# A change to a kernel

A Trainium2 kernel in raw Bass. Each change is traced through the code before it is run; then its result is given, and at the end why.

## The inputs

From the reference program:

~~~python
D_MODEL = 1024
BATCH = 1
SEQ = 256
DEPTH = 2
GRID_W = 64
CTX_LEN = 256
N_EVEN = (DEPTH + 1) // 2
N_ODD = DEPTH // 2
HEAD_DIM = 64
ATTN_HEADS = 8
KV_HEADS = 2
GQA_GROUP = ATTN_HEADS // KV_HEADS
WINDOW = 128
ATTN_BLOCK = 128
ROPE_BASE = 10000.0
GMLP_GROUPS = 8
GMLP_DIM = 64
CHUNK = 128
Q_W = ATTN_HEADS * HEAD_DIM
KV_W = KV_HEADS * HEAD_DIM
A_W = GMLP_GROUPS * GMLP_DIM
IN_W = Q_W + 2 * KV_W + 2 * A_W
MIX_W = Q_W + A_W
POOL_WINDOWS = (2, 4, 8, 16)
POOL_GROUPS = 4
POOL_DIM = D_MODEL // POOL_GROUPS
PEER_HEADS = 8
PEER_NKEYS = 128
PEER_EXPERTS = PEER_NKEYS * PEER_NKEYS
PEER_TOPK = 16
PEER_DKEY = 256
PEER_DHALF = PEER_DKEY // 2
PEER_BLOCK = 128
N_MOD = 6
EPS = 1e-6
DEPTH_2 = 1
NSA_HEADS = 8
NSA_KV_GROUPS = 2
NSA_HEADS_PER_GROUP = NSA_HEADS // NSA_KV_GROUPS
NSA_HEAD_DIM = 64
CMP_BLOCK = 32
CMP_STRIDE = 16
CMP_RATIO = CMP_BLOCK // CMP_STRIDE
CMP_HIDDEN = 256
SLC_BLOCK = 64
SLC_TOPK = 16
WINDOW_2 = 512
Q_BLOCK = 128
GLA_HEADS = 4
GLA_KEY_DIM = 64
def setup_inputs(seed=0):
    out = dict(first_inputs(seed))
    for name, value in second_inputs(seed + 1).items():
        if name != "x":
            out[name + "_2"] = value
    return out
def setup_inputs(seed=0):
    import zlib
    import numpy as np
    out = dict(_drawn_inputs(seed))
    spreads = {}
    factors = {'attn_sink': 8.0,
     'gmlp_b_s': 3.473,
     'pool_scale': 3.291,
     'cmp_pos_k_2': 64.0,
     'cmp_b1_k_2': 64.0,
     'cmp_b2_k_2': 64.0,
     'cmp_pos_v_2': 31.231,
     'cmp_b1_v_2': 28.04,
     'cmp_b2_v_2': 28.212,
     'gla_norm_g_2': 7.335,
     'b_grp_2': 28.96,
     'b_exp_2': 14.339,
     'g_final_2': 8.439,
     'cmp_w1_k_2': 3.696,
     'cmp_w2_k_2': 3.507,
     'g_ffn_2': 4.641}
    for name, (base, spread) in spreads.items():
        noise = np.random.default_rng([zlib.crc32(name.encode()), seed]).standard_normal(out[name].shape)
        drawn = base * np.exp(spread * noise) if base else spread * noise
        out[name] = __import__('jax').numpy.asarray(drawn.astype(out[name].dtype))
    for name, factor in factors.items():
        out[name] = (out[name] * factor).astype(out[name].dtype)
    return out
~~~

## The kernel

This version passes the check below. Parts that the changes do not touch are left out, as marked.

~~~python
from contextlib import ExitStack
import concourse.bass as bass
import numpy as np
from concourse import mybir
F32 = mybir.dt.float32
U32 = mybir.dt.uint32
I32 = mybir.dt.int32
ALU = mybir.AluOpType
ACT = mybir.ActivationFunctionType
AX = mybir.AxisListType.X
P = 128
T = 256
NT = T // P
D = 1024
KT = D // P
# ... lines 16 to 18 left out
RING = 4
# ... lines 20 to 22 left out
HEAD = 16
# ... lines 24 to 37 left out
COL_AT, COL_W = offsets([
    ("c", 8), ("cctx", 8), ("b_a", 2), ("bs", 8), ("posk", 16), ("posv", 16), ("wsT", 1024), ("keysT", 512),
    ("w2k", 128), ("w2v", 128), ("wr", 288), ("wa2", 256)])
ROW_AT, ROW_W = offsets([
# ... lines 42 to 48 left out
FIRST = (0, 2, 1, 3)
# ... lines 50 to 63 left out
    return sum(NT if name in TILED else 1 for name in earlier) + (t if tag in TILED else 0) + 1
def query_no(l, s):
    return 9 * l + s + 2
def normed(tag, n):
    return NT * NORMS.index(tag) + n
def turned(tag, n):
    return 4 * TURNS.index(tag) + n
# ... lines 71 to 85 stand in the diff
    return GROUPS * l + (n - GSLOTS) // PER + 1
# ... lines 87 to 89 left out
def shape_constants():
# ... lines 91 to 108 left out
    row, col = (t // 64).astype(np.float32), (t % 64).astype(np.float32)
# ... lines 110 to 138 left out
def program(nc, a, out):
    ctx = ExitStack()
    with ctx:
# ... lines 142 to 147 left out
        S = Sems()
        const = sb("const", [P, CONST_W])
        cols = sb("cols", [P, COL_W])
        rows = sb("rows", [P, ROW_W])
# ... lines 152 to 155 left out
        hT = sb("hT", [P, KT, T])
# ... lines 157 to 160 left out
        bank = [ctx.enter_context(nc.psum_tensor(f"bank{i}", [P, 512], F32)) for i in range(8)]
# ... lines 162 to 186 left out
        ones = cst("ones")
        band = cst("band").rearrange("p (k g t) -> p k g t", k=NT, g=4)
        wsT = col("wsT").rearrange("p (g q) -> p g q", g=8)
        keysT = col("keysT").rearrange("p (l s n) -> p l s n", l=2, s=2)
        wr = col("wr").rearrange("p (k n) -> p k n", k=KT)
        cv = Carve(0)
# ... lines 193 to 200 stand in the diff
        qk = m1(NT, 640)
# ... lines 202 to 210 left out
        tmp1 = m1(NT * 320)
# ... lines 212 to 222 stand in the diff
        G_arena = pe_(4, 2 * D)
# ... lines 224 to 228 left out
        qb = pe_(4, 4, P)
        gx = qb.rearrange("p a b c -> p (a b c)")[:, 0:D].rearrange("p (a b) -> p a b", a=2)
        s16 = [pe_(16, P), gvec[:, :, :].rearrange("p a b -> p (a b)").rearrange("p (a b) -> p a b", b=P)]
# ... lines 232 to 251 left out
        def dealt(name, c, k=KT):
            chunks = DEALT[name]
            at = k * sum(n for _, n in chunks[:c])
            return a[name][:, at:at + k * chunks[c][1]].rearrange("p (k n) -> p k n", k=k)
        loads, slots, freed, wat = [], [], [], {}
        turn = list(range(RING))
        def enter(load, used, k=None):
            turn.append(turn.pop(0 if k is None else turn.index(k)))
            slots.append(turn[-1])
            loads.append(load)
            freed.append(used)
        def stream(tag, aps, used, places=None):
            wat[tag] = len(loads)
            for c, ap in enumerate(aps):
                enter(ap, used(c), places and places[c])
        lent = {}
        def lend(l):
# ... lines 269 to 271 left out
            for k in lent[l]:
                turn.remove(k)
        def regain(l, at):
            turn[at:at] = lent[l]
# ... lines 276 to 294 stand in the diff
        stream("w1k", [dealt("cmp_w1_k_2", 0, 16)], lambda c: ("hid", 1))
        stream("w1v", [dealt("cmp_w1_v_2", 0, 16)], lambda c: ("hid", 2))
        stream("in2_fill", [dealt("w_in_2", c) for c in Z_ORDER[3:8]], lambda i: ("pin2", 2 * i + 8))
        stream("nsa", [dealt("w_proj_nsa_2", 0, 4)], lambda c: ("branch", 4))
        stream("in2_last", [dealt("w_in_2", c) for c in Z_ORDER[8:10]], lambda i: ("pin2", 2 * i + 18))
# ... lines 300 to 309 stand in the diff
                if i >= first:
                    return wat[tag] + i - first
        def slot(i):
            _, k, n = loads[i].shape
            return ring[:, slots[i], 0:k * n].rearrange("p (k n) -> p k n", k=k)
        w_landed = [S[f"w_landed{i}"] for i in range(RING)]
        def wait_weight(eng, i):
            eng.wait_ge(w_landed[slots[i]], 16 * sum(loads[j] is not None and slots[j] == slots[i] for j in range(i + 1)))
# ... lines 318 to 402 left out
        def flat(ap):
            return ap.rearrange("p a b -> p (a b)")
        block = ctx.enter_context(nc.Block())
        @block.sync
        def _(sp):
# ... lines 408 to 417 stand in the diff
                sp.dma_start(gvec[:, i % 2, :], a["gains"][i:i + 1, :].to_broadcast([P, D])).then_inc(g_landed[i % 2], 16)
            def load_weight(i):
                earlier = [j for j in range(i) if slots[j] == slots[i]]
                if earlier:
                    sem, value = freed[earlier[-1]]
                    sp.wait_ge(S[sem], value)
                sp.dma_start(slot(i), loads[i]).then_inc(w_landed[slots[i]], 16)
            def load_weights(tag, n):
                for i in range(wat[tag], wat[tag] + n):
                    load_weight(i)
# ... lines 428 to 436 left out
            sp.dma_start(ctxn, a["ctx"].rearrange("(t p) d -> p t d", p=P)).then_inc(S["in_ctx"], 16)
            load_weight(wat["in1"])
            load_weight(wat["in1"] + 1)
# ... lines 440 to 484 stand in the diff
            load_weights("in2_fill", 5)
            load_weights("nsa", 1)
# ... lines 487 to 491 left out
            sp.wait_ge(S["x_mix"], NT * 3)
# ... lines 493 to 504 left out
        def _(pool):
            for l in range(2):
                for n in range(PICKS * NT):
# ... lines 508 to 512 left out
                    elif n % (2 * HEAD) == 0:
                        pool.wait_ge(S["idx_ready"], 9 * l + n // (2 * HEAD) + 2)
# ... lines 515 to 522 stand in the diff
                        out=gslot(l, n), out_offset=None, in_=a["experts"],
# ... lines 524 to 526 left out
        def _(act_):
# ... lines 528 to 549 left out
            def transposes_out(tag, dst=hT):
                for g in range(4):
# ... lines 552 to 565 stand in the diff
            root_table()
            def first_out(i):
                act_.wait_ge(S["modp"], i + 1)
                act_.activation(mparts[:, i], bank[i % 2][:, :], ACT.Copy).then_inc(S["modp_ev"], 1)
                act_.wait_ge(S["mod"], i + 1)
                c = FIRST[i]
                act_.activation(flat(mod)[:, 512 * c:512 * c + 512], bank[2 + i % 2][:, :], ACT.Copy).then_inc(S["mod_ev"], 1)
# ... lines 573 to 643 left out
            def peer(l):
                tag = f"t2_{l}"
                def enter(t):
                    act_.wait_ge(S["x_mix"], NT * l + t + 1)
                    tile_sum(x, h, t)
                    tile_root(f"n2_{l}", t)
                def turned_out(g):
                    act_.wait_ge(S["turned"], turned(tag, g + 1))
                    act_.activation(hT[:, 4 * (g % 2):4 * (g % 2) + 4, P * (g // 2):P * (g // 2) + P],
                                    bank[g][:, :].rearrange("p (k t) -> p k t", k=4), ACT.Copy).then_inc(S["turned_ev"], 1)
                def query_out(s):
                    act_.wait_ge(S["pq"], query_no(l, s))
                    act_.activation(flat(qb[:, s % 4]), bank[4 + s % 2][:, :], ACT.Copy).then_inc(S["pq_ev"], 1)
                def head_out(hh):
                    act_.wait_ge(S["pq"], 9 * l + hh + 1)
# ... lines 659 to 668 stand in the diff
                def gate_out(m, head=1):
# ... lines 670 to 672 left out
                    act_.activation(part, part, ACT.Exp).then_inc(S["gate_exp"], 1)
# ... lines 674 to 687 stand in the diff
                    act_.wait_ge(S["down_used"], GROUPS * l + j + 1)
# ... lines 689 to 699 left out
                for j in range(GROUPS):
# ... lines 701 to 704 left out
                    if j - 3 in QUERIED:
                        score_out(QUERIED[j - 3])
                    if j == 4:
# ... lines 708 to 718 stand in the diff
                    if l == 0 and (g, i) == (13, 0):
# ... lines 720 to 878 left out
        def _(v):
            link = Chain(v, S["dve_chain"])
            def bc(ap, axis, n):
                ap = ap.unsqueeze(axis)
                shape = list(ap.shape)
                shape[axis] = n
                return ap.to_broadcast(shape)
# ... lines 886 to 906 left out
            def add_tile(t, banks, gain, tag, done):
                for c in range(2):
                    v.wait_ge(S[tag], 2 * t + c + 1)
                    part = x[:, t, 512 * c:512 * c + 512]
                    link(v.tensor_tensor(gt[:, c], bank[banks[c]][:, :], gain[:, 512 * c:512 * c + 512], ALU.mult))
                    ins = v.tensor_tensor(part, part, gt[:, c], ALU.add)
                    if c:
                        ins.then_inc(S[done], 1)
                    else:
                        link(ins)
# ... lines 917 to 951 left out
                v.tensor_copy(both[:, :, k:k + 1], cols[:, 8 * k:8 * k + 8].rearrange("p (a b) -> p a b", b=1)).then_inc(S["cB"], 1)
            v.tensor_copy(cwin[:, :, 31:32], cols[:, 0:8].rearrange("p (a b) -> p a b", b=1)).then_inc(S["cB"], 1)
# ... lines 954 to 960 left out
            for half in range(2):
                v.wait_ge(S["mod_ev"], 2 * half + 2)
                scale = by_half(mod[:, 1], half)
# ... lines 964 to 1064 left out
            def out1(it):
# ... lines 1066 to 1072 left out
                v.tensor_tensor(heads[:, 2 * (it % 2):2 * (it % 2) + 2],
                                bank[6][:, 256 * (it % 2):256 * (it % 2) + 256].rearrange("p (a j d) -> p a j d", a=2, j=2),
                                bc(by_pair_out(ast[:, 5]), 3, 64), ALU.mult).then_inc(S["attn_o"], 1)
            softmax1(0)
            softmax1(1)
# ... lines 1078 to 1091 stand in the diff
            gain_into(mod[:, 4], "norm2_0").then_inc(S["gain_used"], 1)
            v.wait_ge(S["gain_used"], 2)
            def peer(l):
                def start(t):
                    v.wait_ge(S["x_mix"], NT * l + t + 1)
                    tile_mean(f"n2_{l}", t)
# ... lines 1098 to 1111 stand in the diff
                        for hh in range(h0, h1):
                            ins = v.tensor_tensor(cand[:, hh].rearrange("p (a b) -> p a b", a=16),
# ... lines 1114 to 1148 left out
                def down(g):
                    t, hh = g // 8, g % 8
                    for k in range(HEAD):
                        row = gslot(l, HEAD * g + k)[:, 0:D]
# ... lines 1153 to 1171 left out
                            gates(g // 2 + 1)
                def add_experts(t):
                    v.wait_ge(S["up_used"], GROUPS * l + GROUPS // NT * (t + 1))
                    v.wait_ge(S["pq_ev"], query_no(l, 7))
                    for c in range(2):
                        link(v.tensor_tensor(gx[:, c], bank[2 * t + c][:, :], mod[:, 5, 512 * c:512 * c + 512], ALU.mult))
# ... lines 1178 to 1188 stand in the diff
                        tile_mean("n1_1", 0)
                    if l == 0 and g == 14:
                        v.wait_ge(S["mod_ev"], 16 + 6)
                        gain_into(mod[:, 1], "norm1_1").then_inc(S["gain_used"], 1)
                        pool_scale = wait_gain(v, "pool")
                        v.tensor_tensor(mod[:, 2], mod[:, 2], pool_scale, ALU.mult).then_inc(S["gain_used"], 1)
# ... lines 1195 to 1215 left out
            norm("nmix", x, h, g)
# ... lines 1217 to 1223 stand in the diff
                link(v.tensor_scalar(ang[:, i], cst("inv"), posf[:, i:i + 1], None, ALU.mult))
# ... lines 1225 to 1271 left out
            for t in range(NT):
                link(rope2(qr[:, t, 0:512], z[:, t, Z_Q:Z_Q + 512], rtmp[:, 0:256], 4, t))
# ... lines 1274 to 1279 stand in the diff
            b2k = rows[0:64, ROW_AT["b2k"][0]:ROW_AT["b2k"][0] + 64]
            b2v = rows[0:64, ROW_AT["b2v"][0]:ROW_AT["b2v"][0] + 64]
# ... lines 1282 to 1387 left out
            for i, n in enumerate(HALVES):
                b_first, b_later = halves(flat_b, n)
                first, later = halves(decays[i], n)
# ... lines 1391 to 1405 left out
            for i, n in enumerate(HALVES):
                v.wait_ge(S["lev_exp"], i + 1)
                first, later = halves(decays[i], n)
# ... lines 1409 to 1572 left out
        def _(pe):
            def bc(ap, axis, n):
                ap = ap.unsqueeze(axis)
                shape = list(ap.shape)
                shape[axis] = n
                return ap.to_broadcast(shape)
            def accumulate(dst, pairs):
                for i, (lhsT, rhs) in enumerate(pairs):
                    ins = pe.matmul(dst, lhsT, rhs, start=i == 0, stop=i == len(pairs) - 1)
                return ins
            def tile(ap, t):
                return ap[:, P * t:P * t + P]
# ... lines 1585 to 1587 left out
            def transposes(tag, src, ready, per=1):
                for g in range(4):
# ... lines 1590 to 1594 left out
                    for q in range(4):
# ... lines 1596 to 1609 stand in the diff
                    c, t = k // 2, k % 2
                    if k % 2 == 0:
                        wait_weight(pe, first + c)
# ... lines 1613 to 1615 left out
                    accumulate(bank[4 + k % 4][:, 0:widths[c]], [(tile(hT[:, i], t), w[:, i]) for i in range(KT)]).then_inc(
                        S[tag], 1)
            def quartered(dst, column, w):
                for k in range(2):
                    for j in range(4):
# ... lines 1621 to 1639 stand in the diff
                wait_weight(pe, wat["mod0"] + i)
                if i >= 2:
                    pe.wait_ge(S["modp_ev"], i - 1)
                quartered(bank[i % 2], lambda q: both[:, q], slot(wat["mod0"] + i)).then_inc(S["modp"], 1)
            def first_total(i):
                pe.wait_ge(S["modp_ev"], i + 1)
                if i >= 2:
                    pe.wait_ge(S["mod_ev"], i - 1)
                row = 32 * FIRST[i]
# ... lines 1649 to 1651 left out
            def context_total(i):
# ... lines 1653 to 1656 left out
                row = 32 * FIRST[i]
# ... lines 1658 to 1666 left out
            def in_tiles(*tiles):
                for k in tiles:
                    i, n = wat["in1"] + k // 2, INC[k // 2][1]
                    if k % 2 == 0:
                        wait_weight(pe, i)
                    if k == 3:
                        pe.wait_ge(S["pin1_ev"], 1)
                    elif k == 4:
                        pe.wait_ge(S["a_s_ev"], 4)
                    elif k > 4:
                        pe.wait_ge(S["pin1_ev"], k)
                    accumulate(bank[IN_BANK[k]][:, 0:n], [(tile(hT[:, q], k % 2), slot(i)[:, q]) for q in range(KT)]).then_inc(
# ... lines 1679 to 1690 stand in the diff
            first_part(0)
            pe.wait_ge(S["in_modb"], 64)
# ... lines 1693 to 1701 left out
            pe.wait_ge(S["turned_ev"], turned("t1_0", 4))
            in_tiles(0)
# ... lines 1704 to 1709 stand in the diff
            pe.wait_ge(S["rope1"], 2)
# ... lines 1711 to 1715 left out
            pe.wait_ge(S["turned_ev"], turned("tctx", 4))
# ... lines 1717 to 1724 stand in the diff
                pe.transpose(tile(bank[2], t), qk[:, t, 512:640], ident)
# ... lines 1726 to 1753 left out
            def value1(k):
# ... lines 1755 to 1762 left out
                accumulate(bank[6][:, at:at + 64], [(pT[:, k % 2, b], vals[b]) for b in range(4)]).then_inc(S["a_pv"], 1)
# ... lines 1764 to 1770 stand in the diff
                turn1(4 * it)
                if it < 3:
                    scores1(it + 1, 3)
                for p in range(4):
# ... lines 1775 to 1790 stand in the diff
                gmlp_mix(t)
            pe.wait_ge(S["rows_made"], 1)
            pe.wait_ge(S["a_s_ev"], 16)
            pe.wait_ge(S["pin1_ev"], 8)
            for r in range(8):
                if r >= 4:
                    pe.wait_ge(S["mod_ev"], 8 + r - 3)
                pe.matmul(bank[r % 4][:, :], rows_of(r), mrows, start=True, stop=True).then_inc(S["mod"], 1)
            pe.wait_ge(S["mod_ev"], 16)
# ... lines 1800 to 1806 stand in the diff
                    ins = pe.matmul(bank[4 + k // 2][:, 256 * (k % 2):256 * (k % 2) + 256], tile(h[:, t], k), band[:, t, k // 2],
                                    start=t == 0 and k % 2 == 0, stop=t == NT - 1, skip_group_check=True)
                    if t == NT - 1:
                        ins.then_inc(S["operands"], 1)
            def peer(l):
                tag, ready = f"t2_{l}", f"n2_{l}"
                def turn(t):
                    pe.wait_ge(S["normed"], normed(ready, t + 1))
                    for half in range(2):
                        g = 2 * t + half
                        for q in range(4):
# ... lines 1818 to 1836 stand in the diff
                        ins = pe.matmul(tile(bank[6 + s % 2], k), qb[:, s % 4, k], keysT[:, l, k % 2], start=True, stop=True)
                    ins.then_inc(S["ps"], 1)
                def first_query(hh):
                    i = wat[f"wq{l}"]
                    if hh == 0:
                        wait_weight(pe, i)
                        pe.wait_ge(S["turned_ev"], turned(tag, 2))
                    for k in range(2):
                        ins = accumulate(tile(bank[4 + hh], k),
# ... lines 1846 to 1869 stand in the diff
                    if l == 0 and (g, i) == (BLOCKS - 1, 0):
                        pe.wait_ge(S["mod_ev"], 16 + 10)
# ... lines 1872 to 1874 left out
                    for k in range(PER):
                        row = gslot(l, PER * j + k)[:, D:2 * D]
# ... lines 1877 to 1883 left out
                    if j in QUARTERS:
                        quarter(*QUARTERS[j])
                    if (g, i) == (SHADOW, 7):
# ... lines 1887 to 1899 stand in the diff
            pool_bands(1)
            wait_weight(pe, wat["pool"])
# ... lines 1902 to 2101 left out
            for t in range(NT):
                pe.wait_ge(S["AT"], 2 + 2 * len(HALVES))
                for q in range(2):
                    for c in (2 * t, 2 * t + 1):
                        if c:
                            pe.matmul(bank[t][:, 256 * q:256 * q + 256], QZ[:, q, c], st[:, c, q], start=c in (1, 2), stop=False,
                                      skip_group_check=True)
# ... lines 2109 to 2137 left out
            with pe.If(crowded == 0):
# ... lines 2139 to 2153 left out
                def combine(i):
                    pe.wait_ge(S["ysb_made"], 2 * (i + 1))
                    pe.wait_ge(S["selT_made"], i + 1)
                    for t in range(NT):
                        for c in range(2):
                            ins = pe.matmul(bank[4 + 2 * t + c][:, :], selT[:, t], ysb[:, c], start=i == 0, stop=i == PAIRS - 1,
                                            skip_group_check=True)
# ... lines 2161 to 2213 left out
_ROWS = {"sink": "attn_sink", "glag": "gla_norm_g_2", "b1k": "cmp_b1_k_2", "b1v": "cmp_b1_v_2", "b2k": "cmp_b2_k_2",
# ... lines 2215 to 2235 left out
    cols = np.concatenate([part[n] for n in COL_AT], 1)
    row = {n: f[_ROWS[n]].reshape(-1) for n in _ROWS}
    row["brt"] = np.concatenate([f["b_grp_2"][0], f["b_exp_2"][0]])
    rows = np.concatenate([row[n] for n in ROW_AT])[None]
# ... lines 2240 to 2266 left out
~~~

## The check

Each version is built for the chip and then run in the instruction-level simulator with its race detector on. The run must end, and the outputs must be finite and agree with the reference within bounds. A version can fail by a data race, a semaphore race, a deadlock, NaN or inf, wrong values, a read of memory that it has not written, or a refusal by the build. The simulator fills memory that was never written with NaN and refuses most reads of bytes that still belong to an earlier tile. The race detector takes semaphore waits and drains, with what follows from them, as order. Queue order serves between TensorE's matmuls and transposes, except in the row-tile case below; on another engine it does not order a compute instruction's write after an earlier compute instruction's read, whatever the distance. It also counts as data races, when nothing orders them, two engines on one PSUM bank and 32-partition quadrant, reads included; two matmuls from different row tiles of one tiling mode into one bank and quadrant; and two Pool instructions in which different Q7 cores both read or both write the same 16 partitions, the cores being counted from each operand's start partition. A wait on an engine's compute instruction covers its earlier compute instructions. Most reads of SBUF or PSUM bytes last written under another tensor's name are refused, padding included.

## Change 1, to the kernel above

~~~diff
--- before.py
+++ after.py
@@ -71,15 +71,14 @@
 OPERANDS = {"tq1": 2, "pctx": 2, "tk1": 1, "ppool": 8, "tkc": 2, "th1": 1, "tq2": 4, "tnsa": 2, "tgla": 3, "tkd": 2, "tgo": 2}
 SHADOW = 4
 STEPS = 15
-HIDDEN = [range(10), range(10, 12)]
-EARLY = 3
-QUARTERS = {3 * (i // 2) + i % 2: (2 + (EARLY + i) // 4, (EARLY + i) % 4) for i in range(24 - EARLY)}
+ROWS = 16
+LATE = [{SHADOW: 8, SHADOW + 1: 9}, {SHADOW: 10, SHADOW + 1: 11}]
+TOTALS = [{SHADOW + 1 + c: c for c in range(10)}, {9: 10, 10: 11}]
+QUERY = [(0, 0), (1, 0), (0, 1), (1, 1), (2, 0), (3, 0), (2, 1), (3, 1)]
+QUARTERS = {3 * (i // 2) + i % 2: (3 + i // 4, i % 4) for i in range(20)}
 QUERIED = {j: s for j, (s, k) in QUARTERS.items() if k == 3}
 def selections(l, m, head=1):
     return 9 * l + (m + 1 if m else head) + 1
-def hidden(l, g):
-    c = HIDDEN[l].start + g - SHADOW
-    return [c] if c in HIDDEN[l] else []
 PER = 2
 GROUPS = PICKS * NT // PER
 def slot_free(l, n):
@@ -193,8 +192,7 @@
         mod = cv(6, D)
         m1 = Carve(cv.at)
         hflat = hT.rearrange("p a b -> p (a b)")
-        cB = hflat[:, 0:256].rearrange("p (a b) -> p a b", a=KT)
-        mpart = hflat[:, 512:1536].rearrange("p (a b) -> p a b", a=2)
+        cwin2 = hflat[:, 0:504].rearrange("p (k n) -> p k n", k=KT)
         proj = m1(NT, 1792)
         mixcat = m1(NT, D)
         mparts = mixcat.rearrange("p a (b n) -> p (a b) n", b=2)
@@ -212,11 +210,11 @@
         gst = m1(5, NT * 8)
         asts = [m1(6, 4) for _ in range(2)]
         modb = arena[:, ARENA - 512:ARENA]
-        modb1 = hflat[:, 1536:2048]
         assert m1.at <= ARENA - 512
         own = cst("band")
         cwin = own[:, 0:504].rearrange("p (k n) -> p k n", k=KT)
         mbias, mrows = own[:, 512:1024], own[:, 1024:1536]
+        mrows1 = rows[:, 8:520]
         both = own[:, 1536:1792].rearrange("p (k n) -> p k n", k=KT)
         pat = cst("pat")
         pe_ = Carve(cv.at)
@@ -276,19 +274,25 @@
         stream("mod0", [dealt("mod_w_0", c) for c in FIRST], lambda i: ("modp", i + 1))
         stream("in1", [dealt("attn_in_w", c) for c in range(4)],
                lambda c: (("pin1", 2), ("operands", operand("pctx", 2)), ("pin1", 6), ("pin1", 8))[c])
-        stream("mod0_rest", [dealt("mod_w_0", c) for c in range(4, 12)], lambda i: ("modp", 4 + i + 1), (0, 1, 0, 1, 0, 2, 1, 3))
-        stream("out1", [dealt("attn_out_w", c) for c in range(2)], lambda c: ("pout1", 3 + c), (0, 2))
-        stream("wq0", [dealt("peer_w_q_0", c) for c in range(3)], lambda c: ("pq", query_no(0, 2 * c + 1)), (1, 3, 0))
+        def mod_row(r):
+            return dealt("mod_w_0", 4 + r) if r < 8 else dealt("mod_w_1", r - 8)
+        def query_used(l):
+            return lambda c: ("pq", query_no(l, QUERY.index((c, 1))))
+        stream("rows", [mod_row(r) for r in range(15)], lambda r: ("modp", 4 + r + 1), (0, 0, 1, 0, 1, 0, 2, 1, 0, 2, 1, 0, 3, 2, 1))
+        stream("out1", [dealt("attn_out_w", c) for c in range(2)], lambda c: ("pout1", 3 + c), (0, 3))
+        stream("wq0", [dealt("peer_w_q_0", 0)], query_used(0), (2,))
+        stream("row_last", [mod_row(15)], lambda r: ("modp", 4 + 15 + 1), (1,))
+        stream("wq0_more", [dealt("peer_w_q_0", c) for c in (1, 2)], lambda i: query_used(0)(i + 1), (1, 0))
+        turn[:] = [3, 2, 1, 0]
         lend(0)
-        stream("wq0_last", [dealt("peer_w_q_0", c) for c in range(3, 4)], lambda c: ("pq", query_no(0, 7)))
-        stream("mod1", [dealt("mod_w_1", c) for c in range(10)], lambda c: ("modp", 12 + c + 1))
-        regain(0, 2)
+        stream("wq0_last", [dealt("peer_w_q_0", 3)], lambda c: query_used(0)(3))
+        stream("late0", [mod_row(8 + c) for c in (8, 9)], lambda i: ("modp", 12 + 8 + i + 1))
+        regain(0, 0)
         stream("pool", [dealt("pool_w", 0)], lambda c: ("py_pool", 4))
-        stream("wq1", [dealt("peer_w_q_1", c) for c in range(3)], lambda c: ("pq", query_no(1, 2 * c + 1)))
+        stream("wq1", [dealt("peer_w_q_1", c) for c in range(3)], query_used(1))
         lend(1)
-        stream("wq1_last", [dealt("peer_w_q_1", c) for c in range(3, 4)], lambda c: ("pq", query_no(1, 7)))
-        stream("mod1_rest", [dealt("mod_w_1", c) for c in range(10, 12)],
-               lambda c: ("modp", 12 + 10 + c + 1))
+        stream("wq1_last", [dealt("peer_w_q_1", 3)], lambda c: query_used(1)(3))
+        stream("late1", [mod_row(8 + c) for c in (10, 11)], lambda i: ("modp", 12 + 10 + i + 1))
         stream("in2", [dealt("w_in_2", c) for c in Z_ORDER[0:2]], lambda i: ("pin2", 2 * i + 2))
         regain(1, 0)
         stream("in2_third", [dealt("w_in_2", c) for c in Z_ORDER[2:3]], lambda i: ("pin2", 2 * i + 6))
@@ -300,10 +304,11 @@
         stream("gla", [dealt("w_proj_gla_2", 0, 4)], lambda c: ("branch", 8))
         stream("out2", [dealt("w_out_2", c) for c in range(2)], lambda c: ("pout2", 2 * c + 2))
         def query_load(l, c):
-            return wat[f"wq{l}"] + c if c < 3 else wat[f"wq{l}_last"]
-        def mod_load(c):
-            first = ("mod1", 0) if c < 10 else ("mod1_rest", 10)
-            return wat[first[0]] + c - first[1]
+            if c == 3:
+                return wat[f"wq{l}_last"]
+            return wat["wq0_more"] + c - 1 if l == 0 and c else wat[f"wq{l}"] + c
+        def row_load(r):
+            return wat["rows"] + r if r < 15 else wat["row_last"]
         def z_load(c):
             i = Z_ORDER.index(c)
             for tag, first in (("in2_last", 8), ("in2_fill", 3), ("in2_third", 2), ("in2", 0)):
@@ -408,10 +413,6 @@
             def load_mod_bias():
                 for c in range(4):
                     sp.dma_start(modb[32 * c:32 * c + 1], a["mod_b"][0:1, 512 * c:512 * c + 512]).then_inc(S["in_modb"], 16)
-            def load_mod1_bias(g):
-                for j in range(4):
-                    c = 4 * g + j
-                    sp.dma_start(modb1[32 * j:32 * j + 1], a["mod_b"][1:2, 512 * c:512 * c + 512]).then_inc(S["in_modb"], 16)
             def load_gain(i):
                 if i >= 2:
                     sp.wait_ge(S["gain_used"], i - 1)
@@ -440,45 +441,38 @@
             band_at = CONST_AT["band"][0]
             sp.dma_start(const[:, 288:band_at], a["const"][:, 288:band_at]).then_inc(S["in_const"], 16)
             sp.wait_ge(S["cB"], 1)
-            sp.dma_start(mbias[0:8], a["mod_b"][0, 2048:6144].rearrange("(r n) -> r n", r=8)).then_inc(S["in_pos"], 16)
+            sp.dma_start(mbias[0:8], a["mod_b"][0, 2048:6144].rearrange("(r n) -> r n", r=8)).then_inc(S["in_mbias"], 16)
+            sp.dma_start(mbias[8:20], a["mod_b"][1, :].rearrange("(r n) -> r n", r=12)).then_inc(S["in_mbias"], 16)
             load_weight(wat["in1"] + 2)
             load_weight(wat["in1"] + 3)
             sp.dma_start(cols[:, 16:COL_W], a["cols"][:, 16:COL_W]).then_inc(S["in_cols"], 16)
-            sp.dma_start(rows[:, :], a["rows"].to_broadcast([P, ROW_W])).then_inc(S["in_rows"], 16)
+            sp.dma_start(rows[:, 0:8], a["rows"][:, 0:8].to_broadcast([P, 8])).then_inc(S["in_rows"], 16)
             sp.dma_start(posi[:, :], a["pos3"]).then_inc(S["in_pos"], 16)
             load_gain(1)
-            load_weights("mod0_rest", 8)
+            load_weights("rows", 15)
             load_weights("out1", 2)
-            load_weights("wq0", 2)
-            sp.wait_ge(S["mod"], 16)
+            load_weights("wq0", 1)
+            load_weights("row_last", 1)
+            load_weights("wq0_more", 2)
+            sp.wait_ge(S["rows_made"], 2)
             sp.dma_start(const[:, band_at:CONST_W], a["const"][:, band_at:CONST_W]).then_inc(S["in_const"], 16)
-            load_weight(wat["wq0"] + 2)
             load_weights("wq0_last", 1)
-            sp.wait_ge(S["pq"], query_no(0, 7))
-            load_mod1_bias(0)
-            load_weights("mod1", 6)
-            sp.wait_ge(S["mod"], 16 + 4)
-            load_mod1_bias(1)
-            for c in range(6, 10):
-                load_weight(mod_load(c))
+            load_weights("late0", 2)
             sp.wait_ge(S["idx_ready"], 9)
             load_gain(2)
             load_gain(3)
-            sp.wait_ge(S["mod"], 16 + 8)
-            load_mod1_bias(2)
             load_gain(4)
             sp.wait_ge(S["up_used"], GROUPS)
             load_weights("pool", 1)
             load_weights("wq1", 3)
             load_weights("wq1_last", 1)
-            sp.wait_ge(S["pq"], query_no(1, 7))
-            load_mod1_bias(2)
-            load_weights("mod1_rest", 2)
+            load_weights("late1", 2)
             sp.wait_ge(S["idx_ready"], 18)
             load_gain(5)
             load_gain(6)
             sp.wait_ge(S["up_used"], 2 * GROUPS)
             load_weights("in2", 2)
+            sp.dma_start(rows[:, 8:ROW_W], a["rows"][:, 8:ROW_W].to_broadcast([P, ROW_W - 8])).then_inc(S["in_rows"], 16)
             load_weights("in2_third", 1)
             load_weights("w1k", 1)
             load_weights("w1v", 1)
@@ -515,8 +509,10 @@
                     if n >= GSLOTS:
                         if n % PER == 0:
                             pool.wait_ge(S["up_used"], slot_free(l, n))
+                    elif n == 4 and l == 0:
+                        pool.wait_ge(S["pout1"], 4)
                     elif n == 6:
-                        pool.wait_ge(S["pq"], query_no(l, 1))
+                        pool.wait_ge(S["pq"], query_no(l, QUERY.index((0, 1))))
                     elif l and n == 0:
                         pool.wait_ge(S["up_used"], GROUPS * l)
                     pool.indirect_dma_start(
@@ -552,14 +548,9 @@
                     act_.wait_ge(S["turned"], turned(tag, g + 1))
                     act_.activation(dst[:, 4 * (g % 2):4 * (g % 2) + 4, P * (g // 2):P * (g // 2) + P],
                                     bank[g][:, :].rearrange("p (k t) -> p k t", k=4), ACT.Copy).then_inc(S["turned_ev"], 1)
-            def mod_part_out(n):
-                act_.wait_ge(S["modp"], 12 + n + 1)
-                if n >= 2:
-                    act_.wait_ge(S["mod"], 16 + n - 1)
-                act_.activation(mpart[:, n % 2], bank[4 + n % 2][:, :], ACT.Copy, scale=1.0 / 32).then_inc(S["modp_ev"], 1)
             def mod_total_out(n):
                 act_.wait_ge(S["mod"], 16 + n + 1)
-                act_.activation(flat(mod)[:, 512 * n:512 * n + 512], bank[6 + n % 2][:, :], ACT.Copy).then_inc(S["mod_ev"], 1)
+                act_.activation(flat(mod)[:, 512 * n:512 * n + 512], bank[6][:, :], ACT.Copy).then_inc(S["mod_ev"], 1)
             act_.wait_ge(S["in_c"], 16)
             act_.activation(cols[:, 0:16], cols[:, 0:16], ACT.Silu).then_inc(S["silu_c"], 1)
             act_.wait_ge(S["in_ident"], 16)
@@ -659,10 +650,11 @@
                     act_.activation(flat(qb[:, 0])[:, 256 * hh:256 * hh + 256], bank[4 + hh][:, 0:256], ACT.Copy).then_inc(
                         S["pq_ev"], 1)
                     act_.wait_ge(S["ps"], 9 * l + hh + 1)
-                    act_.activation(s16[0][:, 2 * hh:2 * hh + 2, :], bank[6 + hh][:, 0:256].rearrange("p (a b) -> p a b", a=2),
+                    act_.activation(s16[0][:, 2 * hh:2 * hh + 2, :],
+                                    bank[6][:, 256 * hh:256 * hh + 256].rearrange("p (a b) -> p a b", a=2),
                                     ACT.Copy).then_inc(S["ps_ev"], 1)
                 def score_out(s):
-                    c, t = s // 2, s % 2
+                    c, t = QUERY[s]
                     act_.wait_ge(S["ps"], query_no(l, s))
                     act_.activation(s16[t][:, 4 * c:4 * c + 4, :], bank[6 + s % 2][:, :].rearrange("p (a b) -> p a b", a=4),
                                     ACT.Copy).then_inc(S["ps_ev"], 1)
@@ -674,14 +666,19 @@
                 enter(0)
                 turned_out(0)
                 turned_out(1)
-                enter(1)
+                if l:
+                    enter(1)
                 head_out(0)
                 head_out(1)
-                turned_out(2)
-                turned_out(3)
                 gate_out(0, 0)
                 query_out(1)
                 score_out(1)
+                if l == 0:
+                    enter(1)
+                turned_out(2)
+                turned_out(3)
+                query_out(2)
+                score_out(2)
                 def weigh(j):
                     t, at = PER * j // PICKS, PER * j % PICKS
                     part = act[:, t, at:at + PER]
@@ -708,11 +705,8 @@
                         gate_out(0)
                     if j == 10 or (j % HEAD == 8 and HEAD < j < 7 * HEAD):
                         gate_out(j // HEAD + 1)
-                    for c in hidden(l, g - 1):
-                        if i == 1:
-                            mod_part_out(c)
-                        if i == 5:
-                            mod_total_out(c)
+                    if i == 5 and g in TOTALS[l]:
+                        mod_total_out(TOTALS[l][g])
                     if l == 0 and (g, i) == (11, 0):
                         act_.wait_ge(S["x_peer"], 1)
                         tile_sum(x, h, 0)
@@ -1078,14 +1072,14 @@
             out1(0)
             softmax1(2)
             out1(1)
+            v.wait_ge(S["in_mbias"], 32)
+            v.wait_ge(S["modp"], 12)
+            v.tensor_tensor(mrows, bank[7][:, :], mbias, ALU.add).then_inc(S["rows_made"], 1)
             softmax1(3)
             gmlp_sums()
             out1(2)
             gmlp_scaled()
             out1(3)
-            v.wait_ge(S["in_pos"], 32)
-            v.wait_ge(S["modp"], 12)
-            v.tensor_tensor(mrows, bank[7][:, :], mbias, ALU.add).then_inc(S["rows_made"], 1)
             gmlp_out()
             v.wait_ge(S["attn_o"], 4)
             v.wait_ge(S["mod_ev"], 16)
@@ -1098,14 +1092,15 @@
                     tile_norm(f"n2_{l}", t, x, h, mod[:, 4], mod[:, 3])
                 add_tile(0, (4, 5) if l == 0 else (0, 1), mod[:, 2], ("pout1", "py_pool")[l], "x_mix")
                 start(0)
-                add_tile(1, (6, 7) if l == 0 else (2, 3), mod[:, 2], ("pout1", "py_pool")[l], "x_mix")
-                start(1)
+                if l:
+                    add_tile(1, (2, 3), mod[:, 2], "py_pool", "x_mix")
+                    start(1)
                 def top_k(m, step, h0=0, h1=2):
                     t, c = m // 4, m % 4
                     sides, picks = range(2 * h0, 2 * h1), slice(16 * h0, 16 * h1)
                     heads = h1 - h0
                     if step == 0:
-                        v.wait_ge(S["ps_ev"], query_no(l, 2 * c + t) if h1 == 2 else 9 * l + 1)
+                        v.wait_ge(S["ps_ev"], query_no(l, QUERY.index((c, t))) if h1 == 2 else 9 * l + 1)
                     if step < 5:
                         top16(step, lambda r: v16[:, r // 2, r % 2], lambda r: i16[:, r], lambda r: s16[t][:, 4 * c + r], sides)
                     elif step == 5:
@@ -1178,11 +1173,20 @@
                     v.tensor_tensor(x[:, t], x[:, t], flat(gx), ALU.add).then_inc(S["x_peer"], 1)
                 for step in range(STEPS):
                     top_k(0, step, 0, 1)
+                if l == 0:
+                    v.wait_ge(S["modp"], 4 + ROWS)
+                    v.tensor_tensor(mrows1, bank[7][:, :], mbias, ALU.add).then_inc(S["rows_made"], 1)
+                    add_tile(1, (2, 3), mod[:, 2], "pout1", "x_mix")
+                    start(1)
                 for g in range(BLOCKS):
                     down(g)
                     if g == SHADOW - 1:
                         v.wait_ge(S["pq"], query_no(l, 7))
-                        v.tensor_copy(cB, bc(cols[:, 0:8], 2, 32)).then_inc(S["cB"], 1)
+                        link(v.memset(cwin2, 0.0))
+                        v.tensor_copy(cwin2[:, :, 31:32], cols[:, 0:8].rearrange("p (a b) -> p a b", b=1)).then_inc(S["cB"], 1)
+                    if g == SHADOW + 3:
+                        v.wait_ge(S["modp"], 4 + 18 + 2 * l)
+                        v.tensor_tensor(mrows1, mrows1, bank[7][:, :], ALU.add).then_inc(S["rows_made"], 1)
                     if g == 9:
                         add_experts(0)
                     if l == 0 and g == 12:
@@ -1217,7 +1221,7 @@
             v.wait_ge(S["normed"], normed("nmix", NT))
             v.tensor_copy(stat[:, 8:9], stat[:, 6:7]).then_inc(S["gain_used"], 1)
             posf = stat[:, 12:15]
-            v.wait_ge(S["in_pos"], 32)
+            v.wait_ge(S["in_pos"], 16)
             link(v.tensor_copy(posf, posi[:, :]))
             ang = tang[:, 0:3]
             for i in range(3):
@@ -1274,6 +1278,7 @@
                 link(rope2(qr[:, t, 512:640], z[:, t, Z_KS:Z_KS + 128], rtmp[:, 256:320], 1, t))
                 rope2(qr[:, t, 640:768], z[:, t, Z_KW:Z_KW + 128], rtmp[:, 320:384], 1, t).then_inc(S["rope2"], 1)
             v.wait_ge(S["hid"], 2)
+            v.wait_ge(S["in_rows"], 32)
             b1 = rows[0:64, ROW_AT["b1k"][0]:ROW_AT["b1k"][0] + 512]
             v.tensor_tensor(flat(H1)[0:64], bank[3][0:64, :], b1, ALU.add).then_inc(S["cmp_v"], 1)
             v.wait_ge(S["cmp"], 2)
@@ -1596,14 +1601,12 @@
                         k = 4 * half + q
                         ins = pe.transpose(bank[g][:, P * q:P * q + P], src[:, t, P * k:P * k + P], ident)
                     ins.then_inc(S["turned"], 1)
-            def project_out1():
-                for t in range(NT):
-                    pe.wait_ge(S["turned_ev"], turned("tcat", 2 * t + 2))
-                    for c in range(2):
-                        i = wat["out1"] + c
-                        wait_weight(pe, i)
-                        accumulate(bank[4 + 2 * t + c][:, :], [(tile(hT[:, q], t), slot(i)[:, q]) for q in range(KT)]).then_inc(
-                            S["pout1"], 1)
+            def project_out1(t, c):
+                pe.wait_ge(S["turned_ev"], turned("tcat", 2 * t + 2))
+                i = wat["out1"] + c
+                wait_weight(pe, i)
+                accumulate(bank[(4, 2)[t] + c][:, :], [(tile(hT[:, q], t), slot(i)[:, q]) for q in range(KT)]).then_inc(
+                    S["pout1"], 1)
             def project(tag, first, widths, ready):
                 pe.wait_ge(S["turned_ev"], turned(ready, 4))
                 for k in range(2 * len(widths)):
@@ -1621,19 +1624,19 @@
                         ins = pe.matmul(dst[32 * j:32 * j + 32, :], column(2 * j + k), w[:, 2 * j + k],
                                         start=k == 0, stop=k == 1, skip_group_check=True)
                 return ins
-            def mod_parts(n):
-                wait_weight(pe, mod_load(n))
-                if n >= 2:
-                    pe.wait_ge(S["modp_ev"], 4 + n - 1)
-                quartered(bank[4 + n % 2], lambda q: cB[:, q], slot(mod_load(n))).then_inc(S["modp"], 1)
+            def late_row(l, c):
+                i, r = wat[f"late{l}"] + c % 2, 8 + c
+                wait_weight(pe, i)
+                for k in range(2):
+                    for j in range(4):
+                        ins = pe.matmul(bank[7][32 * j:32 * j + 32, :], cwin2[:, 2 * j + k, 31 - r:63 - r], slot(i)[:, 2 * j + k],
+                                        start=c % 2 == 0 and k == 0, stop=c % 2 == 1 and k == 1, skip_group_check=True)
+                ins.then_inc(S["modp"], 1)
             def mod_total(n):
-                pe.wait_ge(S["modp_ev"], 4 + n + 1)
-                if n >= 2:
-                    pe.wait_ge(S["mod_ev"], 16 + n - 1)
-                row = 32 * (n % 4)
-                pe.matmul(bank[6 + n % 2][:, :], ones, mpart[:, n % 2], start=True, stop=False)
-                pe.matmul(bank[6 + n % 2][:, :], ones[row:row + 1], modb1[row:row + 1], start=False, stop=True).then_inc(
-                    S["mod"], 1)
+                pe.wait_ge(S["rows_made"], 2 if n < 8 else 3 if n < 10 else 4)
+                if n:
+                    pe.wait_ge(S["mod_ev"], 16 + n)
+                pe.matmul(bank[6][:, :], rows_of(8 + n), mrows1, start=True, stop=True).then_inc(S["mod"], 1)
             def rows_of(r):
                 return pat[:, r:r + 1].to_broadcast([P, P])
             def first_part(i):
@@ -1679,12 +1682,14 @@
                         S["pin1"], 1)
             def row_parts(*rows):
                 for r in rows:
-                    i = wat["mod0_rest"] + r
+                    i = row_load(r)
+                    if r == 8:
+                        pe.wait_ge(S["rows_made"], 1)
                     wait_weight(pe, i)
                     for k in range(2):
                         for j in range(4):
                             ins = pe.matmul(bank[7][32 * j:32 * j + 32, :], cwin[:, 2 * j + k, 31 - r:63 - r], slot(i)[:, 2 * j + k],
-                                            start=r == 0 and k == 0, stop=r == 7 and k == 1, skip_group_check=True)
+                                            start=r == 0 and k == 0, stop=r in (7, ROWS - 1) and k == 1, skip_group_check=True)
                     ins.then_inc(S["modp"], 1)
             pe.wait_ge(S["in_ident"], 16)
             pe.wait_ge(S["cB"], 3)
@@ -1704,6 +1709,8 @@
             for i in range(4):
                 context_total(i)
             in_tiles(1, 2, 3)
+            pe.wait_ge(S["cB"], 4)
+            row_parts(0)
             pe.wait_ge(S["mod_ev"], 8)
             pe.wait_ge(S["modp_ev"], 4)
             transposes("tctx", ctxn, "nctx")
@@ -1717,8 +1724,7 @@
             for t in range(NT):
                 accumulate(bank[t][:, 0:256], [(tile(hcT[:, i], t), slot(wat["in1"] + 1)[:, i, 0:256]) for i in range(KT)]).then_inc(
                     S["operands"], 1)
-            pe.wait_ge(S["cB"], 4)
-            row_parts(0)
+            row_parts(1)
             pe.wait_ge(S["rope1"], 4)
             pe.wait_ge(S["operands_ev"], operand("pctx", NT))
             for t in range(NT):
@@ -1764,7 +1770,8 @@
             pe.wait_ge(S["operands_ev"], operand("tk1", 1))
             scores1(0, 0, 1, 2, 3)
             in_tiles(4)
-            row_parts(1)
+            row_parts(2, 3)
+            between = {(1, 1): 6, (1, 3): 7, (2, 1): 10, (2, 3): 11, (3, 1): 13, (3, 3): 14}
             for it in range(4):
                 if it < 3:
                     scores1(it + 1, 0, 1, 2)
@@ -1775,16 +1782,18 @@
                     if p < 3:
                         turn1(4 * it + p + 1)
                     value1(4 * it + p)
-                    if it == 3 and p < 3:
-                        row_parts(5 + p)
+                    if (it, p) in between:
+                        row_parts(between[it, p])
                 if it == 0:
                     in_tiles(5)
-                    row_parts(2)
+                    row_parts(4, 5)
                 elif it == 1:
-                    in_tiles(6, 7)
-                    row_parts(3)
+                    in_tiles(6)
+                    row_parts(8)
+                    in_tiles(7)
+                    row_parts(9)
                 elif it == 2:
-                    row_parts(4)
+                    row_parts(12)
             pe.wait_ge(S["in_cols"], 16)
             pe.wait_ge(S["a_pt_ev"], 16)
             for t in range(NT):
@@ -1800,7 +1809,9 @@
             pe.wait_ge(S["mixed"], NT)
             transposes("tcat", mixcat, "attn_o", per=2)
             pe.wait_ge(S["attn_o"], 4)
-            project_out1()
+            project_out1(0, 0)
+            project_out1(0, 1)
+            project_out1(1, 0)
             def pool_bands(t):
                 pe.wait_ge(S["normed"], normed("n1_1", t + 1))
                 for k in range(8):
@@ -1818,19 +1829,20 @@
                             ins = pe.transpose(tile(bank[g], q), tile(h[:, t], 4 * half + q), ident)
                         ins.then_inc(S["turned"], 1)
                 def quarter(s, k):
-                    c, t = s // 2, s % 2
+                    c, t = QUERY[s]
                     i = query_load(l, c)
                     if k == 0:
                         if t == 0:
                             wait_weight(pe, i)
-                        if c == 0:
-                            pe.wait_ge(S["turned_ev"], turned(tag, 2 * t + 2))
+                        else:
+                            pe.wait_ge(S["turned_ev"], turned(tag, 4))
                         pe.wait_ge(S["pq_ev"], query_no(l, max(s - 2, 0)))
                     ins = accumulate(tile(bank[4 + s % 2], k), [(tile(slot(i)[:, q], k), tile(hT[:, q], t)) for q in range(KT)])
                     if k == 3:
                         ins.then_inc(S["pq"], 1)
                 def scores(s):
-                    t = s % 2
+                    if l == 0 and s == 1:
+                        pe.wait_ge(S["rows_made"], 2)
                     pe.wait_ge(S["pq_ev"], query_no(l, s))
                     pe.wait_ge(S["ps_ev"], query_no(l, max(s - 2, 0)))
                     for k in range(4):
@@ -1846,24 +1858,26 @@
                                          [(tile(slot(i)[:, q], 2 * hh + k), tile(hT[:, q], 0)) for q in range(KT)])
                     ins.then_inc(S["pq"], 1)
                 def first_scores(hh):
-                    if l == 0:
-                        pe.wait_ge(S["x_mix"], NT)
                     pe.wait_ge(S["pq_ev"], 9 * l + hh + 1)
                     for k in range(2):
-                        ins = pe.matmul(tile(bank[6 + hh], k), qb[:, 0, 2 * hh + k], keysT[:, l, k], start=True, stop=True)
+                        ins = pe.matmul(tile(bank[6], 2 * hh + k), qb[:, 0, 2 * hh + k], keysT[:, l, k], start=True, stop=True)
                     ins.then_inc(S["ps"], 1)
                 turn(0)
                 first_query(0)
                 first_scores(0)
+                if l == 0:
+                    row_parts(15)
                 first_query(1)
                 first_scores(1)
+                if l == 0:
+                    project_out1(1, 1)
+                for k in range(4):
+                    quarter(1, k)
+                scores(1)
                 turn(1)
                 for k in range(4):
-                    quarter(1, k)
-                for k in range(EARLY):
                     quarter(2, k)
-                    if k == 0:
-                        scores(1)
+                scores(2)
                 for j in range(GROUPS):
                     g, i = j // 8, j % 8
                     t = g // 8
@@ -1887,13 +1901,10 @@
                         pe.wait_ge(S["cB"], 5 + l)
                         pe.wait_ge(S["pq_ev"], query_no(l, 7))
                         pe.wait_ge(S["ps_ev"], query_no(l, 7))
-                    if i == 7:
-                        for c in hidden(l, g):
-                            mod_parts(c)
-                    if i == 3:
-                        for c in hidden(l, g - 1):
-                            pe.wait_ge(S["in_modb"], 64 * (2 + c // 4 + l))
-                            mod_total(c)
+                    if i == 7 and g in LATE[l]:
+                        late_row(l, LATE[l][g])
+                    if i == 3 and g in TOTALS[l]:
+                        mod_total(TOTALS[l][g])
             peer(0)
             pe.wait_ge(S["x_peer"], 1)
             keep_warm(8, 0)
~~~

### Trace

**Step 1. The diff in order.**
- Constants: `HIDDEN`, `EARLY` and `hidden` go. `ROWS`, `LATE`, `TOTALS`, `QUERY` and a new `QUARTERS` come.
- `cB`, `mpart` and `modb1` go. `cwin2` (hT bytes) and `mrows1` (`rows[:, 8:520]`) come.
- Weight stream: mod_w_1 chunks 0-7 join the row scheme, with fixed ring places. Chunks 8, 9 and 10, 11 become `late0` and `late1`.
- SP: the bias loads go to `mbias[8:20]`, only `rows[:, 0:8]` loads early, and the band load waits on `rows_made` 2.
- Pool: a wait on `pout1` 4 at n == 4.
- ACT: totals come from bank 6 only, `head_out` reads bank 6, and `enter(1)` moves for l = 0.
- DVE: `rows_made` 1 moves earlier, `mrows1` is made, `cwin2` is built, `mrows1` is updated in place at g == 7, and an `in_rows` 32 wait is added.
- PE: `project_out1` is split (banks 4, 5, 2, 3), `late_row` and a new `mod_total` come, and rows and queries are reordered.

**Step 2. Ring places and start-up order.** Row 14 is in ring 1. `row_last` (ring 1) waits for `modp` 19, and `wq0_more[0]` (ring 1) for `modp` 20. PE runs `first_query(0)`, `first_scores(0)`, `row_parts(15)`. `wq0` is in ring 2, freed by row 13. `out1` is in rings 0 and 3. DVE waits `modp` 20 after `top_k(0, ..)`, whose input is `ps_ev` 1, already reachable. `scores(1)` waits `rows_made` 2, which needs nothing later on PE. No cycle shows.

**Step 3. Does `first_scores(1)` meet ACT in bank 6?** Head 0 uses columns 0:256 and head 1 columns 256:512, in the same quadrants. PE waits `pq_ev` 9l+2, which ACT raises in `head_out(1)`, after the bank 6 copy in `head_out(0)`. A wait on an engine's compute instruction covers its earlier compute instructions, so the two are ordered.

**Step 4. Banks 2 and 3 for tile 1.** `project_out1(1, c)` writes banks 2 and 3. The earlier transposed copies there are covered by `turned("tcat", 4)`. `turn(1)` rewrites them only after `normed` for tile 1, which follows DVE's `add_tile(1, (2, 3), ..)`. hT columns 128:256 are rewritten only by `turned_out(2)` and `turned_out(3)`, after PE's later transposes. This closes.

**Step 5. Row windows.** For r = 19, `cwin2[:, k, 12:44]` lies inside 63 columns. `pat[:, r:r+1]` now goes to r = 19; the width of `pat` and the zeroing of `mbias` are in left-out lines. The band load after `rows_made` 2 follows the reads of `cwin`, `mrows` and `both` (PE work before `modp` 20) and of `mbias` (DVE). Ordered.

**Step 6. The split `rows` load.** The second DMA follows `up_used` 2·GROUPS, hence every `mod_total` read. DVE waits `in_rows` 32 before `b1`. Other readers are in left-out lines.

**Step 7. Late rows in bank 7.** PE waits `ps_ev` `query_no(l, 7)` at (4, 7) before `late_row`. `start` is set on the first k of the even chunk for each 32-partition quadrant, and `stop` on the last of the odd one. The Trainium skill puts the cleared bits per bank and quadrant, so four quadrants with one start each are sound. DVE waits `modp` 4+18 = 22, or 24 for l = 1: 4+16+2 and then +2. The counts agree.

**Step 8. Is the in-place update of `mrows1` ordered with PE's reads?** DVE, after `down(7)` in l = 0, runs `v.tensor_tensor(mrows1, mrows1, bank[7][:, :], ALU.add)`. PE's `mod_total(n)` reads `mrows1`, waiting for `rows_made` 2 while n < 8. `TOTALS[0]` puts n = 0, 1, 2, 3 at (5,3), (6,3), (7,3), (8,3).
- n = 0 at j = 43 precedes `late_row` at (5,7), whose `modp` 22 DVE awaits.
- n = 3 at j = 67 needs rows of `down(8)`, issued by DVE after the update.
- n = 2 is at j = 59. Gather slots: four in `G_arena`, then n == 4 tied to ring 3 and n == 6 to ring 2, two rows each, giving GSLOTS = 8. Row 126 is gathered after `up_used` (126-8)//2+1 = 60. That increment belongs to group 59, whose matmuls stand before `mod_total(2)` in the loop body. So DVE's route through rows 126 and 127 covers PE up to the group-59 matmul, not the following `mod_total(2)`. In the other direction, PE at j = 59 needs only DVE's rows up to 119.

Neither printed route orders this read of `rows[:, 8:520]` against the write. The slot count is inferred, but more slots would widen the gap.

**Step 9. Is layer 1's last gate ready for `add_experts(0)`?** Chunks 10 and 11 fill mod columns 5120:6144, which is `mod[:, 5]`. `TOTALS[1]` is `{9: 10, 10: 11}`, and ACT writes with `mod_total_out` at i == 5. Before the change the totals came at g = 5 and 6, since `hidden(l, g - 1)` starts at `SHADOW`. DVE calls `add_experts(0)` right after `down(9)` and reads `mod[:, 5, 512 * c:...]`. Its waits are `up_used` GROUPS + 64, met at (7,7), and `pq_ev`. Neither concerns `mod_ev`.
- c = 0: ACT writes at (9,5), j = 77. DVE's last pair of `down(9)`, row 158, needs `up_used` (158-8)//2+1 = 76 within the layer, group 75. ACT's write after group 77 is not covered, and ACT needs only `down_used` 78 of the 80 groups. This is an unordered write and read.
- c = 1: ACT writes at (10,5), j = 85, which needs `down(10)`, issued after `add_experts(0)`. DVE therefore reads layer 0's gate for this half of tile 0.

The second half is a wrong value on every schedule, and the first half is a race.

**Step 10. Could a hidden wait close Step 9?** The `g == 9` branch is printed with the single call, and the waits and loop head of `add_experts` are printed. A wait in the left-out part of `down` could not cover chunk 11 at g = 10 without a deadlock, because that write depends on `down(10)`.

**Step 11. Other totals.** Totals from n = 1 wait `mod_ev` 16+n before bank 6 is reused, so bank 6 has no conflict between totals. The layer 0 gate in `mod[:, 5]` is not overwritten in layer 0.

**Step 12. Weighing.** Two unordered pairs stand: `mrows1` at l = 0, g = 7, and `mod[:, 5]` at l = 1, g = 9. The stale gate half would also give wrong values, but it would show only when the outputs are compared. The race detector meets an unordered pair earlier in the run. The forecast is a data race, with wrong values as the alternative.

Verdict before the run: it fails with a data race (chance of passing: 4 in 100).

### Result

The version failed with a data race.

~~~text
RaceCondition: Single-core race (core 0)
WRITE(rows) without proper synchronization with prior op READ(rows) which is PE instruction #1079, but this WRITE is only synchronized with PE instructions through #1078.
Prior Instruction I-10365 :  PE Matmult wait:S[mod_ev]>=18 out=[dt.float32@bank6_set:[[512, 128], [1, 512]]] in=[dt.float32@rows_set+8:[[1196, 128], [1, 512]], dt.float32@const_set+266:[[4480, 128], [0, 128]]] start_tensor_calc=True stop_tensor_calc=True tile_size=(128, 128) tile_position=(0, 0)  update:S[mod]++1
Current Instruction I-6341 : DVE TensorTensor wait:S[modp]>=22 out=[dt.float32@rows_set+8:[[1196, 128], [1, 512]]] in=[dt.float32@rows_set+8:[[1196, 128], [1, 512]], dt.float32@bank7_set:[[512, 128], [1, 512]]] op=AluOpType.add  update:S[rows_made]++1
~~~

## Trying a fix

Step 8 found it: prior READ #1079, waiting `mod_ev` 18, is `mod_total(2)`; the DVE WRITE after `modp` 22 is covered only through #1078. The update needs a wait on `mod`. Step 9's late `mod[:, 5]` writes are mended too.

~~~diff
--- before.py
+++ after.py
@@ -74,5 +74,5 @@
 ROWS = 16
 LATE = [{SHADOW: 8, SHADOW + 1: 9}, {SHADOW: 10, SHADOW + 1: 11}]
-TOTALS = [{SHADOW + 1 + c: c for c in range(10)}, {9: 10, 10: 11}]
+TOTALS = [{SHADOW + 1 + c: c for c in range(10)}, {7: 10, 8: 11}]
 QUERY = [(0, 0), (1, 0), (0, 1), (1, 1), (2, 0), (3, 0), (2, 1), (3, 1)]
 QUARTERS = {3 * (i // 2) + i % 2: (3 + i // 4, i % 4) for i in range(20)}
@@ -1167,4 +1167,6 @@
                             gates(g // 2 + 1)
                 def add_experts(t):
+                    if l:
+                        v.wait_ge(S["mod_ev"], 28)
                     v.wait_ge(S["up_used"], GROUPS * l + GROUPS // NT * (t + 1))
                     v.wait_ge(S["pq_ev"], query_no(l, 7))
@@ -1185,5 +1187,6 @@
                         link(v.memset(cwin2, 0.0))
                         v.tensor_copy(cwin2[:, :, 31:32], cols[:, 0:8].rearrange("p (a b) -> p a b", b=1)).then_inc(S["cB"], 1)
-                    if g == SHADOW + 3:
+                    if g == SHADOW + 2:
+                        v.wait_ge(S["mod"], 18 + 8 * l)
                         v.wait_ge(S["modp"], 4 + 18 + 2 * l)
                         v.tensor_tensor(mrows1, mrows1, bank[7][:, :], ALU.add).then_inc(S["rows_made"], 1)
~~~

After `down(6)`, `mod` 18 covers totals 0 and 1; total 2 needs `down(7)`, issued after the update. Layer 1's totals now stand at (7,3) and (8,3), copied by (8,5), so `mod_ev` 28 is reachable after `down(9)`. The waits look free of cycles. Left-out readers of `rows`, or a later fault hidden by this one, remain the main risk. Chance of passing: 80 in 100.

The patched version passed the check.

The run confirms the patch as a whole, and no hunk was tested alone; the patched version was not run on a chip. It cures the fault: at `SHADOW + 2` the update comes before total 2, which needs `down(7)`, and the wait on `mod` supplies the order after total 1's read, which is still needed there. There, with eight slots, the last pair of `down(6)` needs `up_used` (110-8)//2+1 = 52, group 51, whose matmuls stand just before `mod_total(1)`, so slot reuse again stops short of the total. The wait on `mod_ev` 28 likely repeats order that the gather slots give once the totals are earlier.

## Why change 1 failed

The rule comes from the message: a wait reaches only through the signalled instruction and those before it, so slot reuse that ends at a group's matmul does not cover the total behind it. Before the change ACT refilled `mpart` only after a wait on `mod`, which covered the total's read.

Engines are independent on a chip, so the overlap is possible. However, `cwin2` is zero outside one column, so row 10 gets zero added, and this pair alone likely leaves the value unchanged (not run).

Step 9's pair, which the stopped run did not show, has its own rule: a consumer on another engine is safe only if a wait or a chain reaches the producer's last write. Before the change, layer 1's totals stood at blocks 5 and 6, early enough for slot reuse to cover them. The version would still be harmed there: `add_experts(0)` reads half of `mod[:, 5]` before chunk 11 is written.

The trace in hindsight. Step 8 decided it: it named `mod_total(2)` at group 59 and `up_used` 60 as stopping one instruction short. Recounted, (126-8)//2+1 = 60 and 7·8+3 = 59 hold. The message agrees with the inferred eight slots, which rested on left-out lines. Step 9's second fault also recounts, 76 against group 77, and chunk 11 at group 85 comes after the read. The run stopped before showing it, and the patched version has neither part. Step 4's claim that only `turned_out` rewrites hT columns 128:256 leaves out `cwin2`, which covers some of the same bytes. No fault follows, because DVE builds it only after the wait on `pq` for the last query. Step 5's width of `pat` and zeroing of `mbias`, and step 6's other readers of `rows`, stayed on left-out lines. The patched version keeps those parts and passes.

To carry over. When a shared table is updated in place while another engine still reads it on a schedule, find the exact last instruction that each wait or slot-reuse chain covers and compare it with the last read. When a producer is moved to a later block, recheck that its consumer still waits for it.
